# A change to a kernel

A Trainium2 kernel in Tile. Each change is traced through the code before it is run; then its result is given, and at the end why.

## The inputs

From the reference program:

~~~python
D_MODEL = 1024
BATCH = 1
SEQ = 256
DEPTH = 2
PLE_DIM = 256
N_MIXERS = 2
D_FF = 2816
FFN_HALF = 0.5
MLA_HEADS = 16
MLA_Q_RANK = 512
MLA_KV_RANK = 256
MLA_NOPE = 64
MLA_ROPE = 32
MLA_V = 64
ROPE_THETA = 10000.0
FOX_HEADS = 16
FOX_HEAD_DIM = 64
Q_BLOCK = 128
EPS = 1e-6
N_MLA_LAYERS = (DEPTH + N_MIXERS - 1) // N_MIXERS
N_FOX_LAYERS = DEPTH // N_MIXERS
DEPTH_2 = 1
CHUNK = 64
CONV_A_GROUPS = 8
CONV_A_GROUP_DIM = D_MODEL // 16
CONV_A_DIM = CONV_A_GROUPS * CONV_A_GROUP_DIM
CONV_A_WIDTH = 3
DN_HEADS = 4
DN_HEAD_DIM = D_MODEL // 8
DN_DIM = DN_HEADS * DN_HEAD_DIM
DN_CONV_WIDTH = 4
MIX_DIM = CONV_A_DIM + DN_DIM
IN_PROJ_DIM = 3 * CONV_A_DIM + 4 * DN_DIM + 2 * DN_HEADS
N_GROUPS = 4
EXPERTS_PER_GROUP = 8
N_EXPERTS = N_GROUPS * EXPERTS_PER_GROUP
TOP_K = 2
EXPERT_FF = D_MODEL // 2
MOE_BLOCK = 128
_drawn_inputs = setup_inputs
def setup_inputs(seed=0):
    out = dict(first_inputs(seed))
    for name, value in second_inputs(seed + 1).items():
        if name != "x":
            out[name + "_2"] = value
    return out
def setup_inputs(seed=0):
    import zlib
    import numpy as np
    out = dict(_drawn_inputs(seed))
    spreads = {}
    factors = {'dn_norm_g_2': 3.085, 'conv_a_norm_g_2': 2.703, 'ffn_norm_g_2': 2.696}
    for name, (base, spread) in spreads.items():
        noise = np.random.default_rng([zlib.crc32(name.encode()), seed]).standard_normal(out[name].shape)
        drawn = base * np.exp(spread * noise) if base else spread * noise
        out[name] = __import__('jax').numpy.asarray(drawn.astype(out[name].dtype))
    for name, factor in factors.items():
        out[name] = (out[name] * factor).astype(out[name].dtype)
    return out
~~~

## The kernel

This version passes the check below. Parts that the changes do not touch are left out, as marked.

~~~python
from contextlib import ExitStack
import numpy as np
import concourse.bass as bass
import concourse.tile as tile
from concourse import mybir
F32 = mybir.dt.float32
F32R = mybir.dt.float32r
BF16 = mybir.dt.bfloat16
I32 = mybir.dt.int32
AF = mybir.ActivationFunctionType
ALU = mybir.AluOpType
AX = mybir.AxisListType
PSUM = bass.MemoryType.PSUM
P = 128
T = 256
KD = 8
NFF = 22
EPS = 1e-6
CAP = 64
NWS = 4
MORE = (9, 3)
NEG = -1.0e30
_GV = [
# ... lines 24 to 28 left out
_RV = [("qrope", 32), ("krope", 32), ("bf", 16), ("dt", 4), ("alog", 4), ("invf", 16)]
_CV = [("ident", 128), ("ones", 128), ("triu", 128), ("tris", 128), ("cmask", 128),
       ("iota", CAP), ("rev", 8), ("rev4", 4)]
_C2 = [("ninf", 128), ("pinf", 128), ("lv0", 128), ("lvt", 6 * 128), ("sel", 2)]
_SW = [("kpe", 32), ("fox", 16), ("ba", 8), ("rt", 36)]
def _offs(cols):
    d, o = {}, 0
    for n, w in cols:
        d[n] = (o, w)
        o += w
    return d, o
GV, NGV = _offs(_GV)
RV, NRV = _offs(_RV)
CV, NCV = _offs(_CV)
C2, NC2 = _offs(_C2)
SW, NSW = _offs(_SW)
SHAPE = {"in": (8, 256), "out": (2, 1024), "proj": (2, 1024), "gate": (8, 256), "z": (8, 256), "uq": (4, 384),
# ... lines 46 to 74 left out
    def __init__(self, parts, nk, cols):
        self.parts, self.half, self.cols = parts, nk // 2, cols
    def _get(self, k, which):
        j = k % self.half
        return self.parts[k // self.half][which][:, j * self.cols:(j + 1) * self.cols]
    def hi(self, k):
        return self._get(k, 0)
    def lo(self, k):
        return self._get(k, 1)
class Pairs:
    def __init__(self, hi, lo):
        self.h, self.l = hi, lo
    def hi(self, k):
        return self.h[k // 2][:, k % 2]
    def lo(self, k):
        return self.l[k // 2][:, k % 2]
def bc_mid(a, n):
    return a.rearrange("p (o x) -> p o x", o=1).broadcast_to([a.shape[0], n, a.shape[1]])
def bc_last(a, n):
    return a.rearrange("p (x o) -> p x o", o=1).broadcast_to([a.shape[0], a.shape[1], n])
class Builder:
    def __init__(self, ctx, tc, ins, outs, stop=None):
        self.ctx, self.tc, self.nc = ctx, tc, tc.nc
        self.ins, self.outs, self.stop = ins, outs, stop
        ep = ctx.enter_context
        self.cp = ep(tc.tile_pool(name="cp", bufs=1))
        self.pp = ep(tc.tile_pool(name="pp", bufs=1, space=PSUM))
        self.rings = []
        self.ring(6)
        self.plan = stream_plan()
        self.pos = 0
        self.n = 0
    def ring(self, n):
        pool = self.ctx.enter_context(self.tc.tile_pool(name=f"wr{len(self.rings)}", bufs=n, side="right"))
        self.rings.append((pool, n))
        self.order = [p for p, n in self.rings for _ in range(n)]
        self.at = -1
    def raw(self):
        self.at += 1
        return self.order[self.at % len(self.order)].tile([P, 2048], F32, tag="raw", name=self.nm("raw"))
    def open_dense(self):
        self.dense = ExitStack()
        ep, tc = self.dense.enter_context, self.tc
        self.xp = ep(tc.tile_pool(name="xp", bufs=1))
        self.ws = ep(tc.tile_pool(name="ws", bufs=NWS))
        self.sp = ep(tc.tile_pool(name="sp", bufs=2))
    def nm(self, s):
        self.n += 1
        return f"{s}{self.n}"
    def ps(self):
        return self.pp.tile([P, 512], F32, tag="b", name=self.nm("pb"), bufs=2)
    def psf(self):
        return self.pp.tile([P, 512], F32, tag="f", name=self.nm("pf"), bufs=2)
    def ps2(self):
        return self.pp.tile([P, 2, 512], F32, tag="a", name=self.nm("pa"), bufs=2)
    def load_consts(self):
        nc, cp = self.nc, self.cp
        self.gv = cp.tile([P, NGV], F32, name="gv")
        self.h = [cp.tile([P, 2, T], F32, name=f"h{i}") for i in range(4)]
        self.cv = cp.tile([P, NCV], F32, name="cv")
        self.rv = cp.tile([P, NRV], F32, name="rv")
        self.pos_i = cp.tile([P, 2], I32, name="pos_i")
# ... lines 137 to 144 left out
    def more_consts(self):
        nc, cp = self.nc, self.cp
        self.identb = cp.tile([P, P], BF16, name="identb")
        self.maskb = cp.tile([P, P], BF16, name="maskb")
        nc.vector.tensor_copy(self.identb, self.ident)
        nc.vector.tensor_copy(self.maskb, self.c("cmask"))
        raw = self.raw()
        nc.scalar.dma_start(raw[:, :KD * NSW], self.ins["smallw"])
        self.swhi, self.swlo = {}, {}
        for n, (o, wd) in SW.items():
            v = raw[:, KD * o:KD * (o + wd)].rearrange("p (k c) -> p k c", k=KD)
            if n == "rt":
                self.rw = cp.tile([P, KD, wd], F32, name="rw")
                o, w_ = GV["ffn2nd"]
                nc.vector.tensor_mul(self.rw, v, bc_last(self.gv[:, o:o + w_], wd))
            else:
                self.swhi[n] = self.xp.tile([P, KD, wd], F32R, name=f"swh_{n}")
                self.swlo[n] = self.xp.tile([P, KD, wd], F32R, name=f"swl_{n}")
                self.split(self.swhi[n], self.swlo[n], v)
    def c(self, n):
        o, w = CV[n]
        return self.cv[:, o:o + w]
    def g(self, n, i=0):
        o, w = GV[n]
        return self.gv[:, o + i:o + i + 1]
    def r(self, n):
        o, w = RV[n]
        return self.rv[:, o:o + w]
    def w(self, *key):
# ... lines 174 to 179 left out
        raw = self.raw()
        nc.sync.dma_start(raw[:, :n], self.ins["wall"][i][:, :n])
        parts = []
        for s in range(2):
            hi = self.ws.tile([P, 1024], F32R, tag="whi", name=self.nm("whi"))
            lo = self.ws.tile([P, 1024], F32R, tag="wlo", name=self.nm("wlo"))
# ... lines 186 to 191 left out
    def on_pool(self, key, s):
        f, _, kind, i = key
        if kind in ("uq", "ukv"):
            return i > 0
        if kind == "qkv":
            return i > 2
        return kind == "wo" and s == 1 or f == "blk2" and kind not in ("dq", "wo") and s == 1
    def split(self, hi, lo, src, gain=None):
        nc = self.nc
        if gain is None:
            nc.scalar.copy(hi, src)
            nc.vector.tensor_tensor(lo, src, hi.bitcast(F32), ALU.subtract)
        else:
            nc.scalar.activation(hi, src, AF.Copy, scale=gain)
            nc.vector.scalar_tensor_tensor(lo, src, gain, hi.bitcast(F32), ALU.mult, ALU.subtract)
    def tri(self, out, a, b, first, last, skip=False):
        nc = self.nc
        kw = dict(skip_group_check=skip)
        nc.tensor.matmul(out, a[0], b[0], start=first, stop=False, **kw)
        nc.tensor.matmul(out, a[0], b[1], start=False, stop=False, **kw)
        nc.tensor.matmul(out, a[1], b[0], start=False, stop=last, **kw)
    def rsqrt(self, pool, src, inv, tag, mult=None):
        nc = self.nc
        n = src.shape[1]
        t = [pool.tile([P, n], F32, tag=f"{tag}{i}", name=self.nm(tag)) for i in range(3)]
        m, r, u = t
        nc.vector.tensor_scalar(m, src, inv, EPS, ALU.mult, ALU.add)
        nc.vector.tensor_single_scalar(u.bitcast(I32), m.bitcast(I32), 1, ALU.logical_shift_right)
        nc.vector.tensor_scalar(r.bitcast(I32), u.bitcast(I32), -1, 0x5F3759DF, ALU.mult, ALU.add)
        for _ in range(3):
            nc.vector.tensor_mul(u, r, r)
            nc.vector.scalar_tensor_tensor(u, u, -0.5, m, ALU.mult, ALU.mult)
            nc.vector.scalar_tensor_tensor(r, u, 1.5, r, ALU.add, ALU.mult)
        if mult is not None:
            nc.vector.tensor_scalar(r, r, mult, None, ALU.mult)
        return r
    def tok_bc(self, out, col):
        self.nc.tensor.matmul(out, col.broadcast_to([P, P]), self.ident, start=True, stop=True)
    def xtiles(self):
        hi = [self.xp.tile([P, 2, T], F32R, tag=f"xh{i}", name=self.nm("xh")) for i in range(4)]
        lo = [self.xp.tile([P, 2, T], F32R, tag=f"xl{i}", name=self.nm("xl")) for i in range(4)]
        return Pairs(hi, lo)
    def prep(self, gname, bc=True):
        nc = self.nc
        X = self.xtiles()
        for k in range(KD):
            self.split(X.hi(k), X.lo(k), self.h[k // 2][:, k % 2], self.g(gname, k))
        acc = self.sp.tile([P, 512], F32, tag="sqa", name=self.nm("sqa"), bufs=1)
        for i in range(4):
# ... lines 241 to 244 left out
            sq = self.sp.tile([P, 512], F32, tag="sq", name=self.nm("sq"))
# ... lines 246 to 248 left out
        rT = self.tok_rstd([acc], 1.0 / 1024)
# ... lines 250 to 254 left out
        rB = self.sp.tile([P, T], F32, tag="rB", name=self.nm("rB"))
        nc.scalar.copy(rB, pb[:, :T])
        return X, rB, rT
    def tok_rstd(self, ss, inv):
        nc = self.nc
        pt = self.ps()
        for i, a in enumerate(ss):
            for t in range(2):
                nc.tensor.matmul(pt[:, 2 * i + t:2 * i + t + 1], a[:, t * P:(t + 1) * P], self.ones[:, :1],
                                 start=True, stop=True)
        return self.rsqrt(self.sp, pt[:, :2 * len(ss)], inv, "rT")
    def proj(self, jobs, nk, outer=False):
        if outer:
            for k in range(nk):
                for out, a, b, opens in jobs:
                    self.tri(out, a(k), b(k), k == 0 and opens, k == nk - 1, skip=True)
        else:
            for out, a, b, _ in jobs:
                for k in range(nk):
                    self.tri(out, a(k), b(k), k == 0, k == nk - 1)
    def ws_jobs(self, out, w, X, k0=0, cols=(0, 1), opens=True):
        jobs = []
        for n, s in enumerate(cols):
            c = slice(s * P, (s + 1) * P)
            jobs.append((out[:, n * T:(n + 1) * T], lambda k, c=c: (w.hi(k)[:, c], w.lo(k)[:, c]),
                         lambda k: (X.hi(k0 + k), X.lo(k0 + k)), opens and n == 0))
        return jobs
    def xs_job(self, out, w, X, t, c=None, k0=0, wk0=0, opens=True):
        ts = slice(t * P, (t + 1) * P)
        c = slice(None) if c is None else c
        return (out, lambda k: (X.hi(k0 + k)[:, ts], X.lo(k0 + k)[:, ts]),
                lambda k: (w.hi(wk0 + k)[:, c], w.lo(wk0 + k)[:, c]), opens)
    def small(self, n, X):
        wd = SW[n][1]
        pt = self.ps()
        hi, lo = self.swhi[n], self.swlo[n]
        for t in range(2):
            ts = slice(t * P, (t + 1) * P)
            for k in range(KD):
                self.tri(pt[:, t * wd:(t + 1) * wd], (X.hi(k)[:, ts], X.lo(k)[:, ts]), (hi[:, k], lo[:, k]),
                         k == 0, k == KD - 1)
        return pt[:, :2 * wd].rearrange("p (t c) -> p t c", t=2)
    def add_h(self, i, ps, scale=1.0):
        h = self.h[i].rearrange("p k t -> p (k t)")
        if scale == 1.0:
            self.nc.vector.tensor_add(h, ps, h)
        else:
            self.nc.vector.scalar_tensor_tensor(h, ps, scale, h, ALU.mult, ALU.add)
    def ffn(self, f, l):
        with self.tc.tile_pool(name="fp", bufs=2) as fp:
            self.ffn_(fp, f, l)
    def ffn_(self, fp, f, l):
        nc = self.nc
        X, rB, _ = self.prep(f"{f}_{l}")
# ... lines 309 to 311 left out
        def out_pair(j):
            w = self.w(f, l, "out", j)
            ahi, alo = acts.pop(j)
            last = j == half - 1
            order = [(d, s) for d in range(KD) for s in range(2)] if last else [(d, s) for s in range(2) for d in range(KD)]
            for d, s in order:
                c = slice(d * P, (d + 1) * P)
                ts = slice(s * T, (s + 1) * T)
                self.tri(acc[d // 2][:, (d % 2) * T:(d % 2 + 1) * T], (w.hi(s)[:, c], w.lo(s)[:, c]),
                         (ahi[:, ts], alo[:, ts]), j == 0 and s == 0 and d % 2 == 0, last and s == 1, skip=True)
                if last and s == 1 and d % 2 == 1:
                    self.add_h(d // 2, acc[d // 2], 0.5)
        for j in range(half):
# ... lines 325 to 331 left out
            tt = fp.tile([P, 4, T], F32, tag="tt", name=self.nm("tt"))
# ... lines 333 to 335 left out
            ahi = fp.tile([P, 512], F32R, tag="ahi", name=self.nm("ahi"), bufs=4)
            alo = fp.tile([P, 512], F32R, tag="alo", name=self.nm("alo"), bufs=4)
# ... lines 338 to 343 left out
    def ple_load(self, pool, l):
        raw = self.raw()
        self.nc.scalar.dma_start(raw[:, :512], self.ins["pT"][l])
        hi = pool.tile([P, 2, T], F32R, tag="phi", name=self.nm("phi"))
        lo = pool.tile([P, 2, T], F32R, tag="plo", name=self.nm("plo"))
        self.split(hi.rearrange("p k t -> p (k t)"), lo.rearrange("p k t -> p (k t)"), raw[:, :512])
        self.XP = Pairs([hi], [lo])
    def ple(self, l):
        with self.tc.tile_pool(name="fp", bufs=2) as fp:
            self.ple_(fp, l)
    def ple_(self, fp, l):
        nc = self.nc
        w = self.w("ple", l, "proj", 0)
        pps = fp.tile([P, 4, 512], F32, tag="pps", name=self.nm("pps"), bufs=1)
# ... lines 358 to 362 left out
        X, rB, _ = self.prep(f"ple_{l}")
        for i in range(4):
            o = self.psf()
            self.proj(self.ws_jobs(o, self.w("ple", l, "gate", i), X), KD, outer=i == 0)
            a = fp.tile([P, 512], F32, tag="pa", name=self.nm("pa"))
# ... lines 368 to 371 left out
    def attn_qk(self, pool, q, aug=None, scale=None):
        nc = self.nc
        kw = dict(skip_group_check=True)
        S = self.ps2()
# ... lines 376 to 388 left out
        mx = pool.tile([P, 2, 2], F32, tag="mx", name=self.nm("mx"))
        nb = pool.tile([P, 2, 2], F32, tag="nb", name=self.nm("nb"))
        rs = pool.tile([P, 2, 2], F32, tag="rs", name=self.nm("rs"))
# ... lines 392 to 398 left out
        p = pool.tile([P, 2, 3 * P], F32, tag="pr", name=self.nm("pr"))
# ... lines 400 to 408 left out
    def attn_pv(self, pool, p, v, o):
        nc = self.nc
        pT = pool.tile([P, 2, 3 * P], F32, tag="pT", name=self.nm("pT"))
# ... lines 412 to 439 left out
    def wo(self, key, X, hf, dh):
        w = self.w(key, 0, "wo", 2 * hf + dh)
        for i in range(2):
            o = self.psf()
            self.proj(self.ws_jobs(o, w, X, k0=4 * hf, cols=(2 * i, 2 * i + 1)), 4)
            self.add_h(2 * dh + i, o)
    def rope(self, pool, x, nh):
        nc = self.nc
        t = [pool.tile([P, 2, nh, 16], F32, tag=f"ro{nh}_{i}", name=self.nm("ro")) for i in range(4)]
        cb, sb = [a.rearrange("p t (o f) -> p t o f", o=1).broadcast_to([P, 2, nh, 16]) for a in (self.cos, self.sin)]
        x1, x2 = x[:, :, :, 0:16], x[:, :, :, 16:32]
        nc.vector.tensor_mul(t[0], x1, cb)
        nc.vector.tensor_mul(t[1], x2, sb)
        nc.vector.tensor_mul(t[2], x1, sb)
        nc.vector.tensor_mul(t[3], x2, cb)
        nc.vector.tensor_sub(x1, t[0], t[1])
        nc.vector.tensor_add(x2, t[2], t[3])
    def angles(self):
        nc, cp = self.nc, self.cp
        posf = cp.tile([P, 2], F32, name="posf")
        nc.vector.tensor_copy(posf, self.pos_i)
        ang = cp.tile([P, 2, 16], F32, name="ang")
# ... lines 462 to 471 left out
        for nme, shift in (("sin", 0.0), ("cos", 0.25)):
            k = cp.tile([P, 2, 16], F32, name=f"k_{nme}")
            y = cp.tile([P, 2, 16], F32, name=f"y_{nme}")
# ... lines 475 to 487 left out
    def mla(self):
        nc, tc = self.nc, self.tc
        with tc.tile_pool(name="mla", bufs=2) as mp, tc.tile_pool(name="mla1", bufs=1) as m1:
# ... lines 491 to 496 left out
            C = Pairs([m1.tile([P, 2, T], F32R, name=f"czh{i}") for i in range(3)],
                      [m1.tile([P, 2, T], F32R, name=f"czl{i}") for i in range(3)])
            sq = mp.tile([P, 6, T], F32, tag="big", name=self.nm("sqz"), bufs=1)
# ... lines 500 to 505 left out
            rl = m1.tile([P, 4], F32, name="rl")
            kpe = m1.tile([P, 2, 1, 32], F32, name="kpe")
            sp1 = m1.tile([P, 2], F32, name="sp1")
            def latent_norms():
# ... lines 510 to 518 left out
                r2 = m1.tile([P, 2], F32, name="r2")
                ms = m1.tile([P, 4], F32, name="ms")
# ... lines 521 to 525 left out
            def shared_key():
                for t in range(2):
                    nc.scalar.activation(kpe[:, t, 0], pk[:, t], AF.Copy, scale=rT[:, t:t + 1])
                    s3 = mp.tile([P, 32], F32, tag="s3", name=self.nm("s3"))
                    nc.scalar.activation(s3, kpe[:, t, 0], AF.Square, accum_out=sp1[:, t:t + 1])
                nc.vector.tensor_mul(kpe[:, :, 0], kpe[:, :, 0], bc_mid(self.r("krope"), 2))
                self.rope(m1, kpe, 1)
            O = self.xtiles()
            G = {}
            wkv = {}
            def proj_q(g):
# ... lines 537 to 539 left out
                q = mp.tile([P, 2, 4, 96], F32, tag="q", name=self.nm("q"), bufs=3)
# ... lines 541 to 548 left out
            def proj_kv(g):
                k_ = mp.tile([P, 2, 4, 96], F32, tag="k", name=self.nm("k"), bufs=3)
                v = mp.tile([P, 2, 256], F32, tag="v", name=self.nm("v"), bufs=3)
                for t in range(2):
                    o = self.psf()
                    self.proj([self.xs_job(o, wkv[g // 2], C, t, k0=4, wk0=2 * (g % 2))], 2)
                    nc.scalar.activation(k_[:, t, :, 0:64], o[:, 0:256].rearrange("p (h d) -> p h d", h=4), AF.Copy,
                                         scale=rl[:, 2 + t:3 + t])
                    nc.scalar.activation(v[:, t], o[:, 256:512], AF.Copy, scale=rl[:, 2 + t:3 + t])
                G[g] += [k_, v]
            def norms(g):
                q, k_, _ = G[g]
                sq = mp.tile([P, 6, T], F32, tag="big", name=self.nm("sqh"), bufs=1).rearrange("p a b -> p (a b)")
                sq1 = sq[:, 0:768].rearrange("p (t h d) -> p t h d", t=2, h=4)
                sq2 = sq[:, 768:1280].rearrange("p (t h d) -> p t h d", t=2, h=4)
                ss = mp.tile([P, 2, 2, 4], F32, tag="ss", name=self.nm("ss"))
# ... lines 565 to 571 left out
                rq = mp.tile([P, 2, 4], F32, tag="rq", name=self.nm("rq"), bufs=3)
# ... lines 573 to 580 left out
            def trans(g):
                tr = []
                for src, gn in ((G[g][0], "mlaq"), (G[g][1], "mlak")):
                    d = mp.tile([96, 4, T], F32, tag=gn + "T", name=self.nm(gn))
# ... lines 585 to 597 left out
            def qk(p):
                g, jj = p // 2, p % 2
                tr = G[g][4]
                return self.attn_qk(mp, [(tr[0][:, 2 * jj + j], tr[1][:, 2 * jj + j]) for j in range(2)],
                                    scale=G[g][3][:, :, 2 * jj:2 * jj + 2])
            def pv(p, pr):
                v, jj = G[p // 2][2], p % 2
                self.attn_pv(mp, pr, lambda j, t: v[:, t, (2 * jj + j) * 64:(2 * jj + j + 1) * 64], (O.hi(p), O.lo(p)))
            def fill(p, place):
                g = p // 2
                if place == 0:
                    if g + 2 < 4:
                        (proj_q, proj_kv)[p % 2](g + 2)
                    if p % 2 == 1 and g + 1 < 4:
                        trans(g + 1)
                elif p % 2 == 1 and g + 2 < 4:
                    norms(g + 2)
# ... lines 615 to 623 left out
    def fox(self):
        nc, tc = self.nc, self.tc
        with tc.tile_pool(name="fox", bufs=2) as mp, tc.tile_pool(name="fox1", bufs=1) as m1, \
                tc.tile_pool(name="foxd", bufs=1, space=bass.MemoryType.DRAM) as dp:
            X, _, rT = self.prep("mix_1", bc=False)
            cd = dp.tile([4, 16, T], F32, name="cd")
            aug = m1.tile([P, 2, 4, T], F32R, name="aug")
            nc.gpsimd.memset(aug.bitcast(F32), 1.0)
            def decay():
                pf = self.small("fox", X)
                f = m1.tile([P, 2, 16], F32, name="ff")
                fa = m1.tile([P, 2, 16], F32, name="ffa")
# ... lines 636 to 645 left out
                rows = [m1.tile([16, T], F32R, name=n) for n in ("chi", "clo", "nhi", "nlo")]
# ... lines 647 to 655 left out
            O = Pairs([m1.tile([P, 2, T], F32R, name=f"foh{i}") for i in range(4)],
                      [m1.tile([P, 2, T], F32R, name=f"fol{i}") for i in range(4)])
            G = {}
            def group(g):
                G[g] = {"qk": mp.tile([P, 2, 2, 4, 64], F32, tag="qk", name=self.nm("qk"), bufs=3),
                        "v": mp.tile([P, 2, 256], F32, tag="v", name=self.nm("v"), bufs=3)}
            def job(g, n):
                o = self.ps2()[:, 0] if g + n == 0 else self.psf()
                w = self.w("fox", 0, "qkv", 3 * g + n)
                return o, [self.xs_job(o[:, t * T:(t + 1) * T], w, X, t, opens=t == 0) for t in range(2)]
            def evac(g, n, o):
                for t in range(2):
                    dst = G[g]["v"][:, t] if n == 2 else G[g]["qk"][:, n, t].rearrange("p h d -> p (h d)")
                    nc.scalar.activation(dst, o[:, t * T:(t + 1) * T], AF.Copy, scale=rT[:, t:t + 1])
            def project(g, n, outer=False):
                if g not in G:
                    group(g)
                o, j = job(g, n)
                self.proj(j, KD, outer)
                evac(g, n, o)
            def norms(g):
                sq = mp.tile([P, 16, 64], F32, tag="big", name=self.nm("sqh"))
                q16 = G[g]["qk"].rearrange("p a t h d -> p (a t h) d")
                ss = mp.tile([P, 16], F32, tag="ss", name=self.nm("ss"))
                nc.scalar.activation(sq, q16, AF.Square)
                nc.vector.tensor_reduce(ss, sq, AX.X, ALU.add)
                rr = self.rsqrt(mp, ss, 1.0 / 64, "hr")
                nc.vector.tensor_scalar(rr[:, 0:8], rr[:, 0:8], 64.0 ** -0.5, None, ALU.mult)
                nc.vector.tensor_mul(q16, q16, bc_last(rr, 64))
            def trans(g):
                tr = []
                for n, gn in ((0, "foxq"), (1, "foxk")):
                    d = mp.tile([P, 2, T], F32, tag=gn + "T", name=self.nm(gn))
# ... lines 689 to 700 left out
            def qk(p):
                g, jj = p // 2, p % 2
                tr = G[g]["tr"]
                rows = slice(32 * g, 32 * g + 4)
                return self.attn_qk(mp, [(tr[0][j * 64:(j + 1) * 64, jj], tr[1][j * 64:(j + 1) * 64, jj]) for j in range(2)],
                                    aug=lambda j: (aug[rows, 0, 2 * jj + j], aug[rows, 1, 2 * jj + j]))
            def pv(p, pr):
                v, jj = G[p // 2]["v"], p % 2
                self.attn_pv(mp, pr, lambda j, t: v[:, t, (2 * jj + j) * 64:(2 * jj + j + 1) * 64], (O.hi(p), O.lo(p)))
# ... lines 710 to 733 left out
    def blk2(self):
        nc, tc = self.nc, self.tc
        Y = None
        with tc.tile_pool(name="b2", bufs=2) as mp, tc.tile_pool(name="b21", bufs=1) as m1:
            c2 = m1.tile([P, NC2], F32, name="c2")
# ... lines 739 to 741 left out
            PAD = 3
            def h4(a):
                return a.rearrange("p (h k) -> p h k", h=4)
            def m512(n):
                return m1.tile([P, 512], F32, tag=n, name=n)
            def sm(n, w_=8):
                return m1.tile([P, w_], F32, name=n)
            def project(n, evac, outer=False):
                for i in range(2):
                    o = self.psf()
                    self.proj(self.ws_jobs(o, self.w("blk2", 0, n, i), X), KD, outer=outer and i == 0)
                    evac(i, o.rearrange("p (s t) -> p s t", s=2))
            def scaled(n, dst, outer=False):
                project(n, lambda i, o: nc.vector.tensor_mul(dst[:, 2 * i:2 * i + 2], o, bc_mid(rB, 2)), outer)
            def t4(a):
                return a.rearrange("p i (s t) -> p (i s) t", s=2)
            def padded(n, outer=False):
                cb = mp.tile([P, 4, PAD + T], F32, tag="cb", name=self.nm("cb"))
                nc.vector.memset(cb[:, :, 0:PAD], 0.0)
                scaled(n, cb[:, :, PAD:], outer)
                return cb
            def conv(y, cb, gname, k, first, stride):
                off = PAD + 1 - k
                for f in range(4):
                    nc.scalar.activation(y[:, f], cb[:, f, off:off + T], AF.Copy, scale=self.g(gname, first + f))
                    for j in range(1, k):
                        nc.vector.scalar_tensor_tensor(y[:, f], cb[:, f, off + j:off + j + T],
                                                       self.g(gname, stride * j + first + f), y[:, f], ALU.mult, ALU.add)
            def norm_cols(y, sel, ncol, inv, mult=None):
                pt = self.ps()
                for f in range(4):
                    for t in range(2):
                        c = (f * 2 + t) * ncol
                        nc.tensor.matmul(pt[:, c:c + ncol], y[:, f, t * P:(t + 1) * P], sel, start=True, stop=True)
                return self.rsqrt(mp, pt[:, :8 * ncol], inv, f"nc{ncol}", mult)
            def norm_bc(r):
                pb = self.ps2()
                pf = pb.rearrange("p i t -> p (i t)")
                for c in range(8):
                    self.tok_bc(pf[:, c * P:(c + 1) * P], r[:, c:c + 1])
                return t4(pb)
            def sq4():
                return m1.tile([P, 4, T], F32, tag="sq4", name=self.nm("sq4"))
            def front(ti, n, outer=False):
                cb = padded(n, outer)
                y = m1.tile([P, 4, T], F32, tag=n, name=n)
                conv(y, cb, "dnconv", 4, 4 * ti, 12)
                nc.scalar.activation(y, y, AF.Silu)
                if n == "dv":
                    return y, None
                sq = sq4()
                nc.scalar.activation(sq, y, AF.Square)
                return y, sq
            def normed(y, sq, mult):
                r = norm_cols(sq, self.ones[:, :1], 1, 1.0, mult)
                nc.vector.tensor_mul(y, y, norm_bc(r))
# ... lines 798 to 800 left out
            for t in range(2):
                ts = slice(4 * t, 4 * t + 4)
                nc.vector.tensor_scalar(beta[:, ts], pb[:, t, 0:4], rT[:, t:t + 1], None, ALU.mult)
                nc.vector.scalar_tensor_tensor(al[:, ts], pb[:, t, 4:8], rT[:, t:t + 1], self.r("dt"), ALU.mult, ALU.add)
            normed(qT, sqq, 128.0 ** -0.5)
            kT, sqk = front(1, "dk")
            nc.vector.scalar_tensor_tensor(ab, al, -1.0, al, ALU.mult, ALU.max)
            nc.scalar.activation(ab, ab, AF.Exp, scale=-1.0)
            nc.scalar.activation(beta, beta, AF.Exp, scale=-1.0)
            nc.scalar.activation(ea, self.r("alog"), AF.Exp)
            nc.scalar.activation(ab, ab, AF.Ln, bias=1.0)
            nc.vector.tensor_scalar(beta, beta, 1.0, None, ALU.add)
            nc.vector.reciprocal(beta, beta)
            nc.vector.scalar_tensor_tensor(al, al, 0.0, ab, ALU.max, ALU.add)
            nc.vector.scalar_tensor_tensor(al.rearrange("p (t h) -> p t h", t=2), al.rearrange("p (t h) -> p t h", t=2),
                                           -1.0, bc_mid(ea, 2), ALU.mult, ALU.mult)
            pg = self.ps()
            nc.tensor.matmul(pg[:, :8], self.c("triu"), al, start=True, stop=True)
            gc, eg, kd = sm("gc"), sm("eg", 4), sm("kd", 4)
            nc.vector.tensor_copy(gc, pg[:, :8])
            normed(kT, sqk, None)
            dec, decT = [m512("dec0"), m512("dec1")], [m512("decT0"), m512("decT1")]
            egb = m512("egb")
            for t in range(2):
                G = self.ps()
# ... lines 826 to 838 left out
            for t in range(2):
                nc.scalar.activation(decT[t], decT[t], AF.Exp)
                nc.scalar.activation(dec[t], dec[t], AF.Exp, scale=-1.0)
            inT, XX = decT, [m1.tile([P, 2, 512], F32, name=f"XX{t}") for t in range(2)]
            L = dec
# ... lines 844 to 858 left out
            for t in range(2):
                l0 = mp.tile([P, 512], F32, tag="P2", name=self.nm("l0"))
# ... lines 861 to 866 left out
            for l in range(1, 7):
                for t in range(2):
# ... lines 869 to 872 left out
                    P2 = mp.tile([P, 512], F32, tag="P2", name=self.nm("P2"))
# ... lines 874 to 885 left out
            XT = [XX[t][:, 1] for t in range(2)]
# ... lines 887 to 898 left out
            nc.vector.tensor_mul(h4(qd), qT[:, :, P:T], h4(egb))
            be = sm("be", 4)
            nc.vector.tensor_mul(be, beta[:, 4:8], eg)
            def per_head(f):
                o = self.ps()
                for h in range(4):
                    hs = slice(h * P, (h + 1) * P)
                    a, b = f(h, hs)
                    nc.tensor.matmul(o[:, hs], a, b, start=True, stop=True)
                return o
            vn0, S1 = [m1.tile([P, 512], F32, tag=f"dec{i}", name=n) for i, n in enumerate(("vn0", "S1"))]
            r1 = m1.tile([P, 512], F32, tag="egb", name="r1")
            vn1 = m1.tile([P, 512], F32, tag="kdec", name="vn1")
# ... lines 912 to 917 left out
            ah = m1.tile([P, 4, T], F32, name="ah")
# ... lines 919 to 921 left out
            ya = m1.tile([P, 4, T], F32, name="ya")
# ... lines 923 to 925 left out
            sz = m1.tile([P, 4, T], F32, tag="dq", name="sz")
            scaled("dz", sz)
            nc.scalar.activation(sz, sz, AF.Silu)
            sq = sq4()
            nc.scalar.activation(sq, ya, AF.Square)
            r = norm_cols(sq, cc["sel"], 2, 1.0 / 64)
            ex = m1.tile([P, 16, 64], F32, tag="sq4", name="ex")
# ... lines 933 to 939 left out
            Y = self.xtiles()
            for k in range(4):
                self.split(Y.hi(k), Y.lo(k), ya[:, k], self.g("convag", k))
            yb = m1.tile([P, 4, T], F32, tag="dv", name="yb")
            sq = sq4()
            for i in range(2):
# ... lines 946 to 954 left out
                pv = po.rearrange("p (s t) -> p s t", s=2)
                nc.scalar.activation(sq[:, 2 * i:2 * i + 2], pv, AF.Square)
                nc.vector.tensor_mul(yb[:, 2 * i:2 * i + 2], pv, sz[:, 2 * i:2 * i + 2])
            r = norm_cols(sq, self.ones[:, :1], 1, 1.0 / 128)
# ... lines 959 to 964 left out
    def moe(self):
        nc, tc = self.nc, self.tc
        with tc.tile_pool(name="moe", bufs=2) as mp, tc.tile_pool(name="moe1", bufs=1) as m1:
            def sm(shape, n):
                return m1.tile(shape, F32, name=n)
            gb = self.raw()
            nc.scalar.dma_start(gb[:, :1024], self.ins["gb"][:, 0:1024])
            self.ring(MORE[1])
            pl = self.ps2()[:, 0, 0:72].rearrange("p (t c) -> p t c", t=2)
# ... lines 974 to 978 left out
            for hf in range(2):
                for t in range(2):
# ... lines 981 to 984 left out
                    pts.append((t, hf, pt))
            ht = {}
            hg = m1.tile([P, 2, 1024], F32, name="hg")
            ssh = sm([P, 2, 2], "ssh")
            for t, hf, pt in pts:
                d = ht[t, hf] = self.h[2 * t + hf].rearrange("p k t -> p (k t)")
                nc.scalar.copy(d, pt)
            lg = sm([P, 2, 36], "lg")
            nc.vector.tensor_copy(lg, pl)
            def bl(a, n):
                return a.rearrange("p (t o) -> p t o", o=1).broadcast_to(list(a.shape) + [n])
# ... lines 996 to 998 left out
            def first_max(src, n, rev, pre):
                m, oh, mi = sm([P, 2], pre + "m"), sm([P, 2, n], pre + "oh"), sm([P, 2], pre + "mi")
                nc.vector.tensor_reduce(m, src, AX.X, ALU.max)
                nc.vector.tensor_tensor(oh, src, bl(m, n), ALU.is_equal)
                nc.vector.tensor_mul(oh, oh, rev)
                nc.vector.tensor_reduce(mi, oh, AX.X, ALU.max)
                nc.vector.tensor_tensor(oh, rev, bl(mi, n), ALU.is_equal)
                return m, oh
            gm, goh = first_max(gl, 4, rev4, "g")
            gob = goh.rearrange("p t (g o) -> p t g o", o=1).broadcast_to([P, 2, 4, 8])
            sel, el = sm([P, 2, 4, 8], "sel"), sm([P, 2, 8], "el")
            nc.vector.tensor_mul(sel, el4, gob)
            nc.vector.tensor_reduce(el, sel.rearrange("p t g e -> p t e g"), AX.X, ALU.add)
            m1_, oh1 = first_max(el, 8, rev8, "e1")
            e2 = sm([P, 2, 8], "e2")
            nc.vector.scalar_tensor_tensor(e2, oh1, NEG, el, ALU.mult, ALU.add)
            m2_, oh2 = first_max(e2, 8, rev8, "e2")
            me, M = sm([P, 2, 8], "me"), sm([P, 2, 4, 8], "M")
            nc.vector.tensor_add(me, oh1, oh2)
            def eb(a):
                return a.rearrange("p t (o e) -> p t o e", o=1).broadcast_to([P, 2, 4, 8])
# ... lines 1020 to 1024 left out
            nc.tensor.matmul(pr[:, 32:64], self.c("tris"), Mf[:, 1], start=False, stop=True)
            rk = sm([P, 2, 32], "rk")
            nc.vector.scalar_tensor_tensor(rk, pr[:, :64].rearrange("p (t e) -> p t e", t=2), 1.0, Mf, ALU.add, ALU.mult)
            nc.vector.tensor_scalar(rk, rk, -1.0, None, ALU.add)
            for t, hf, _ in pts:
                nc.vector.tensor_mul(hg[:, t, hf * 512:(hf + 1) * 512], ht[t, hf], gb[:, hf * 512:(hf + 1) * 512])
            for t, hf, _ in pts:
                sq = mp.tile([P, 512], F32, tag="ea", name=self.nm("msq"))
                nc.scalar.activation(sq, ht[t, hf], AF.Square, accum_out=ssh[:, t, hf:hf + 1])
            ms = sm([P, 2], "ms")
            nc.vector.tensor_add(ms, ssh[:, :, 0], ssh[:, :, 1])
            rT = self.rsqrt(m1, ms, 1.0 / 1024, "mrT")
            ge, gp = sm([P, 2, 4], "ge"), sm([P, 2], "gp")
            nc.vector.tensor_sub(ge, gl, bl(gm, 4))
            x2, g1, g2 = sm([P, 2], "x2"), sm([P, 2], "g1"), sm([P, 2], "g2")
            nc.vector.tensor_sub(x2, m2_, m1_)
            nc.vector.tensor_mul(x2, x2, rT)
            nc.scalar.activation(x2, x2, AF.Exp)
            for t in range(2):
                nc.scalar.activation(ge[:, t], ge[:, t], AF.Exp, scale=rT[:, t:t + 1], accum_out=gp[:, t:t + 1])
            nc.vector.scalar_tensor_tensor(g1, x2, 1.0, gp, ALU.add, ALU.mult)
            nc.vector.reciprocal(g1, g1)
            nc.vector.tensor_mul(g2, g1, x2)
            ga, GA = sm([P, 2, 8], "ga"), sm([P, 2, 4, 8], "GA")
            nc.vector.tensor_mul(oh1, oh1, bl(g1, 8))
            nc.vector.tensor_mul(oh2, oh2, bl(g2, 8))
            nc.vector.tensor_add(ga, oh1, oh2)
            nc.vector.tensor_mul(GA, gob, eb(ga))
            GAf = GA.rearrange("p t g e -> p t (g e)")
            mx, m0, mi = sm([P, 1], "ovm"), sm([1, 1], "ovs"), m1.tile([1, 1], I32, name="ovi")
            nc.vector.tensor_reduce(mx, rk.rearrange("p t e -> p (t e)"), AX.X, ALU.max)
            pt = self.ps()
            nc.tensor.transpose(pt[:1, :P], mx, self.ident)
            nc.vector.tensor_reduce(m0, pt[:1, :P], AX.X, ALU.max)
            nc.vector.tensor_copy(mi, m0)
            top = nc.values_load(mi[0:1, 0:1], min_val=-1, max_val=T)
            iota = self.c("iota")
            loads, cur = [(e, kk) for pr_ in range(16) for kk in range(6) for e in (2 * pr_, 2 * pr_ + 1)], {}
            ahead = len(self.order) - 4
            def load(i):
                while len(cur) < min(len(loads), i + ahead):
                    e, kk = loads[len(cur)]
                    raw = self.raw()
                    nc.sync.dma_start(raw, self.ins["eall"][e * 6 + kk])
                    cur[len(cur)] = raw
                return cur[i]
            def gather(p):
                oh = mp.tile([P, 2, 2 * CAP], F32, tag="oh", name=self.nm("oh"))
                og = mp.tile([P, 2, 2 * CAP], F32, tag="og", name=self.nm("og"))
                for t in range(2):
                    for e in range(2):
                        c, sl = slice(2 * p + e, 2 * p + e + 1), slice(e * CAP, (e + 1) * CAP)
                        nc.vector.tensor_scalar(oh[:, t, sl], iota, rk[:, t, c], rT[:, t:t + 1], ALU.is_equal, ALU.mult)
                        nc.vector.tensor_scalar(og[:, t, sl], iota, rk[:, t, c], GAf[:, t, c], ALU.is_equal, ALU.mult)
                xe = mp.tile([P, KD, 2 * CAP], F32, tag="xe", name=self.nm("xe"))
                for hf in range(2):
                    px = (self.ps, self.psf)[hf]()
                    for k in range(4):
                        for t in range(2):
                            nc.tensor.matmul(px[:, k * P:(k + 1) * P], hg[:, t, (4 * hf + k) * P:(4 * hf + k + 1) * P],
                                             oh[:, t], start=t == 0, stop=t == 1)
                    d = xe[:, 4 * hf:4 * hf + 4].rearrange("p k s -> p (k s)")
                    if hf == 0:
                        nc.scalar.copy(d, px)
                    else:
                        nc.vector.tensor_copy(d, px)
                pw = self.ps()
                for t in range(2):
                    nc.tensor.transpose(pw[:, t * P:(t + 1) * P], og[:, t], self.ident)
                gw = mp.tile([P, T], F32, tag="gw", name=self.nm("gw"))
                nc.vector.tensor_copy(gw, pw[:, :T])
                return xe, gw
            def halves(i, e, s, q):
                return cur[i + e][:, s * 1024 + q * 512:s * 1024 + (q + 1) * 512]
            nxt = gather(0)
            for p in range(16):
                xe, gw = nxt
                c0 = 12 * p
                pgu = self.ps2()
                for kk in range(4):
                    load(c0 + 2 * kk + 1)
                    for s in range(2):
                        k = 2 * kk + s
                        for q in range(2):
                            for e in range(2):
                                nc.tensor.matmul(pgu[e * 64:(e + 1) * 64, q], xe[:, k, e * CAP:(e + 1) * CAP],
                                                 halves(c0 + 2 * kk, e, s, q), start=k == 0, stop=k == KD - 1)
                a = mp.tile([P, 512], F32, tag="ea", name=self.nm("ea"))
                nc.scalar.activation(a, pgu[:, 0], AF.Silu)
                nc.vector.tensor_mul(a, a, pgu[:, 1])
                if p < 15:
                    nxt = gather(p + 1)
                pt = self.psf()
                for k in range(4):
                    nc.tensor.transpose(pt[:, k * P:(k + 1) * P], a[:, k * P:(k + 1) * P], self.ident)
                aT = mp.tile([P, 512], F32, tag="eaT", name=self.nm("eaT"))
                nc.vector.tensor_copy(aT, pt)
                py = self.ps2()
                for kk in range(2):
                    load(c0 + 8 + 2 * kk + 1)
                    for s in range(2):
                        k = 2 * kk + s
                        for q in range(2):
                            for e in range(2):
                                nc.tensor.matmul(py[e * 64:(e + 1) * 64, q], aT[:, k * P + e * 64:k * P + (e + 1) * 64],
                                                 halves(c0 + 8 + 2 * kk, e, s, q), start=k == 0, stop=k == 3)
                for q in range(2):
                    y = mp.tile([P, 512], F32, tag="ey", name=self.nm("ey"))
                    nc.scalar.copy(y, py[:, q])
                    for t in range(2):
                        pc = (self.ps, self.psf)[t]()
                        nc.tensor.matmul(pc, gw[:, t * P:(t + 1) * P], y, start=True, stop=True)
                        nc.vector.tensor_add(ht[t, q], pc, ht[t, q])
            self.overflow(top, m1, mp, rk, GAf, hg, rT, ht)
            fg = self.raw()
            nc.sync.dma_start(fg[:, :1024], self.ins["gb"][:, 1024:2048])
            sf = sm([P, 2, 2], "sf")
            og = [[mp.tile([P, 512], F32, tag=n, name=self.nm("fo")) for n in ("ey", "eaT")] for _ in range(2)]
            for q in range(2):
                for t in range(2):
                    sq = mp.tile([P, 512], F32, tag="ea", name=self.nm("fsq"))
                    nc.scalar.activation(sq, ht[t, q], AF.Square, accum_out=sf[:, t, q:q + 1])
            for t in range(2):
                nc.gpsimd.tensor_tensor(og[t][1], ht[t, 1], fg[:, 512:1024], ALU.mult)
            ms = sm([P, 2], "fms")
            nc.vector.tensor_add(ms, sf[:, :, 0], sf[:, :, 1])
            r = self.rsqrt(m1, ms, 1.0 / 1024, "frT")
            for t in range(2):
                nc.vector.scalar_tensor_tensor(og[t][0], ht[t, 0], r[:, t:t + 1], fg[:, 0:512], ALU.mult, ALU.mult)
                nc.scalar.activation(og[t][1], og[t][1], AF.Copy, scale=r[:, t:t + 1])
                for q in range(2):
                    (nc.sync, nc.scalar)[q].dma_start(self.outs["out"][t * P:(t + 1) * P, q * 512:(q + 1) * 512], og[t][q])
    def overflow(self, top, m1, mp, rk, GAf, hg, rT, ht):
        nc, tc = self.nc, self.tc
        with tc.If(top >= CAP):
            ov = m1.tile([P, 2, 32], F32, name="ovg")
            nc.vector.tensor_scalar(ov, rk, float(CAP), None, ALU.is_ge)
            nc.vector.tensor_mul(ov, ov, GAf)
            hT = []
            for t in range(2):
                x = mp.tile([P, KD, P], F32, tag="xe", name=self.nm("ohT"))
                for hf in range(2):
                    hn = mp.tile([P, 512], F32, tag="ea", name=self.nm("ohn"))
                    nc.vector.tensor_scalar(hn, hg[:, t, hf * 512:(hf + 1) * 512], rT[:, t:t + 1], None, ALU.mult)
                    pt = self.ps()
                    for k in range(4):
                        nc.tensor.transpose(pt[:, k * P:(k + 1) * P], hn[:, k * P:(k + 1) * P], self.ident)
                    nc.vector.tensor_copy(x[:, 4 * hf:4 * hf + 4].rearrange("p k t -> p (k t)"), pt)
                hT.append(x)
            with tc.For_i(0, 32, 1) as e:
                def load(kk):
                    raw = self.raw()
                    nc.sync.dma_start(raw.rearrange("p (o c) -> p o c", o=1),
                                      self.ins["eall"][bass.ds(e * 6 + kk, 1)].rearrange("o p c -> p o c"))
                    return raw
                pgu = [self.ps2() for _ in range(2)]
                for kk in range(4):
                    raw = load(kk)
                    for s in range(2):
                        k = 2 * kk + s
                        for t in range(2):
                            for q in range(2):
                                nc.tensor.matmul(pgu[t][:, q], hT[t][:, k],
                                                 raw[:, s * 1024 + q * 512:s * 1024 + (q + 1) * 512],
                                                 start=k == 0, stop=k == KD - 1)
                aT = []
                for t in range(2):
                    a = mp.tile([P, 512], F32, tag="ea", name=self.nm("oa"))
                    nc.scalar.activation(a, pgu[t][:, 0], AF.Silu)
                    nc.vector.tensor_mul(a, a, pgu[t][:, 1])
                    pt = self.ps()
                    for k in range(4):
                        nc.tensor.transpose(pt[:, k * P:(k + 1) * P], a[:, k * P:(k + 1) * P], self.ident)
                    b = mp.tile([P, 512], F32, tag="eaT", name=self.nm("oaT"))
                    nc.vector.tensor_copy(b, pt)
                    aT.append(b)
                py = [self.ps2() for _ in range(2)]
                for kk in range(2):
                    raw = load(4 + kk)
                    for s in range(2):
                        k = 2 * kk + s
                        for t in range(2):
                            for q in range(2):
                                nc.tensor.matmul(py[t][:, q], aT[t][:, k * P:(k + 1) * P],
                                                 raw[:, s * 1024 + q * 512:s * 1024 + (q + 1) * 512],
                                                 start=k == 0, stop=k == 3)
                for t in range(2):
                    for q in range(2):
                        d = ht[t, q]
                        nc.vector.scalar_tensor_tensor(d, py[t][:, q], ov[:, t, bass.ds(e, 1)], d, ALU.mult, ALU.add)
    def run(self):
# ... lines 1216 to 1218 left out
        def stage(name, fn, *a):
            fn(*a)
            if self.stop == name:
                for i in range(4):
                    nc.sync.dma_start(self.outs["dbg"][:, 2 * i:2 * i + 2], self.h[i])
                self.dense.close()
                return True
            return False
        for l in range(2):
# ... lines 1228 to 1234 left out
            with self.tc.tile_pool(name="ph", bufs=1) as ph:
# ... lines 1236 to 1244 left out
def _f(a):
    return np.asarray(a)
def _kt(w):
    k, n = w.shape
    return w.reshape(k // P, P, n).transpose(1, 0, 2)
def pack(I):
    A = {}
# ... lines 1252 to 1258 left out
    def col(v):
        return v.reshape(-1, P).T
    gq, gk = _f(I["mla_g_qn"])[0], _f(I["mla_g_kn"])[0]
    one = np.ones(64, np.float32)
    gv = {"qlat": col(_f(I["mla_g_q_lat"])[0]), "kvlat": col(_f(I["mla_g_kv_lat"])[0]),
          "mlaq": cat([gq[:64], one])[:, None], "mlak": cat([gk[:64], one])[:, None],
          "foxq": np.tile(_f(I["fox_g_qn"])[0], 2)[:, None], "foxk": np.tile(_f(I["fox_g_kn"])[0], 2)[:, None],
# ... lines 1266 to 1277 left out
    rv = {"qrope": gq[64:], "krope": gk[64:], "bf": _f(I["fox_b_f"])[0], "dt": _f(I["dn_dt_bias_2"])[0],
          "alog": _f(I["dn_a_log_2"])[0], "invf": invf}
    A["gb"] = np.ascontiguousarray(np.broadcast_to(cat([_f(I["ffn_norm_g_2"])[0], _f(I["final_norm_g_2"])])[None], (P, 2048)))
    A["rv"] = np.ascontiguousarray(np.broadcast_to(cat([rv[n] for n, _ in _RV])[None], (P, NRV)))
    i = np.arange(P)
# ... lines 1283 to 1300 left out
    plan = stream_plan()
    wall = np.empty((len(plan), P, 2048), np.float32)
    for n, (f, l, kind, i) in enumerate(plan):
        if kind == "in":
# ... lines 1305 to 1343 left out
def kernel(**inputs):
# ... lines 1345 to 1348 left out
    ins = {n: nc.dram_tensor(f"in_{n}", a.shape, mybir.dt.from_np(a.dtype), kind="ExternalInput").ap()
           for n, a in arrays.items()}
    outs = {"out": nc.dram_tensor("out_0", (T, 1024), F32, kind="ExternalOutput").ap()}
    with tile.TileContext(nc) as tc:
        with ExitStack() as ctx:
            Builder(ctx, tc, ins, outs).run()
    r = run_bass_kernel_spmd(nc, [{f"in_{n}": a for n, a in arrays.items()}], core_ids=[0])
    return r.results[0]["out_0"].reshape(1, T, 1024)
~~~

## The check

Each version is built for the chip and then run in the instruction-level simulator with its race detector on. The run must end, and the outputs must be finite and agree with the reference within bounds. A version can fail by a data race, a semaphore race, a deadlock, NaN or inf, wrong values, a read of memory that it has not written, or a refusal by the build. The simulator fills memory that was never written with NaN and refuses most reads of bytes that still belong to an earlier tile. Tile gives a tile its slot at its first write; tiles of one tag take their slots in the order in which the code first writes them, while other ready work may be reordered; a deadlock over slots is found when the kernel is built.

## Change 1, to the kernel above

~~~diff
--- before.py
+++ after.py
@@ -1060,7 +1060,7 @@
             top = nc.values_load(mi[0:1, 0:1], min_val=-1, max_val=T)
             iota = self.c("iota")
             loads, cur = [(e, kk) for pr_ in range(16) for kk in range(6) for e in (2 * pr_, 2 * pr_ + 1)], {}
-            ahead = len(self.order) - 4
+            ahead = 14
             def load(i):
                 while len(cur) < min(len(loads), i + ahead):
                     e, kk = loads[len(cur)]
@@ -1096,10 +1096,17 @@
                 return xe, gw
             def halves(i, e, s, q):
                 return cur[i + e][:, s * 1024 + q * 512:s * 1024 + (q + 1) * 512]
+            fg = hg.rearrange("p t d -> p (t d)")
+            sf = sm([P, 2, 2], "sf")
             nxt = gather(0)
             for p in range(16):
                 xe, gw = nxt
                 c0 = 12 * p
+                if p == 15:
+                    load(c0)
+                    assert len(cur) == len(loads) and len(self.order) >= 18
+                    self.overflow(top, m1, mp, rk, GAf, hg, rT, ht)
+                    nc.scalar.dma_start(fg[:, 0:1024], self.ins["gb"][:, 1024:2048])
                 pgu = self.ps2()
                 for kk in range(4):
                     load(c0 + 2 * kk + 1)
@@ -1135,25 +1142,19 @@
                         pc = (self.ps, self.psf)[t]()
                         nc.tensor.matmul(pc, gw[:, t * P:(t + 1) * P], y, start=True, stop=True)
                         nc.vector.tensor_add(ht[t, q], pc, ht[t, q])
-            self.overflow(top, m1, mp, rk, GAf, hg, rT, ht)
-            fg = self.raw()
-            nc.sync.dma_start(fg[:, :1024], self.ins["gb"][:, 1024:2048])
-            sf = sm([P, 2, 2], "sf")
-            og = [[mp.tile([P, 512], F32, tag=n, name=self.nm("fo")) for n in ("ey", "eaT")] for _ in range(2)]
-            for q in range(2):
-                for t in range(2):
-                    sq = mp.tile([P, 512], F32, tag="ea", name=self.nm("fsq"))
-                    nc.scalar.activation(sq, ht[t, q], AF.Square, accum_out=sf[:, t, q:q + 1])
-            for t in range(2):
-                nc.gpsimd.tensor_tensor(og[t][1], ht[t, 1], fg[:, 512:1024], ALU.mult)
+                        if p == 15:
+                            sq = mp.tile([P, 512], F32, tag="ea", name=self.nm("fsq"))
+                            nc.scalar.activation(sq, ht[t, q], AF.Square, accum_out=sf[:, t, q:q + 1])
+                            if q == 1:
+                                nc.gpsimd.tensor_tensor(ht[t, 1], ht[t, 1], fg[:, 512:1024], ALU.mult)
             ms = sm([P, 2], "fms")
             nc.vector.tensor_add(ms, sf[:, :, 0], sf[:, :, 1])
             r = self.rsqrt(m1, ms, 1.0 / 1024, "frT")
             for t in range(2):
-                nc.vector.scalar_tensor_tensor(og[t][0], ht[t, 0], r[:, t:t + 1], fg[:, 0:512], ALU.mult, ALU.mult)
-                nc.scalar.activation(og[t][1], og[t][1], AF.Copy, scale=r[:, t:t + 1])
+                nc.vector.scalar_tensor_tensor(ht[t, 0], ht[t, 0], r[:, t:t + 1], fg[:, 0:512], ALU.mult, ALU.mult)
+                nc.scalar.activation(ht[t, 1], ht[t, 1], AF.Copy, scale=r[:, t:t + 1])
                 for q in range(2):
-                    (nc.sync, nc.scalar)[q].dma_start(self.outs["out"][t * P:(t + 1) * P, q * 512:(q + 1) * 512], og[t][q])
+                    (nc.sync, nc.scalar)[q].dma_start(self.outs["out"][t * P:(t + 1) * P, q * 512:(q + 1) * 512], ht[t, q])
     def overflow(self, top, m1, mp, rk, GAf, hg, rT, ht):
         nc, tc = self.nc, self.tc
         with tc.If(top >= CAP):
~~~

### Trace

1. The hunks, in order.
   - Hunk 1: `ahead = len(self.order) - 4` becomes `ahead = 14`. It touches the prefetch depth over the `raw` rings.
   - Hunk 2: adds `fg`, a flat view of `hg`, and moves `sf` up. At `p == 15`, before `pgu`, it adds `load(c0)`, an assert, the call of `self.overflow(...)`, and a DMA of 1024 columns into `fg`. This touches `raw` slots, the `mp` tags `xe`, `ea` and `eaT`, the PSUM tags `b` and `a`, `ht` and `hg`.
   - Hunk 3: removes the late overflow call, the `raw` tile for `fg` and the `og` tiles. It moves the squares into the `p == 15` trip, and scales and stores `ht` in place.

2. Prefetch depth. The printed rings are `self.ring(6)` and `self.ring(MORE[1])`, with `MORE = (9, 3)`. The call using `MORE[0]` would be in a part that is left out. If it is there, `len(self.order)` is 6 + 9 + 3 = 18, and 18 - 4 = 14, the same number as before. The assert's `>= 18` agrees with that sum. The constant alters nothing under that count.

3. Does `load(c0)` at p = 15 disturb the stream? At p = 14, c0 = 168.
   - The last call there is `load(168 + 8 + 2 + 1)` = `load(179)`, which fills up to min(192, 193) = 192.
   - `load(180)` therefore finds `len(cur)` at 192 and creates nothing, and `len(cur) == len(loads)` holds.

4. Do the overflow's weights overwrite the weights of p = 15? Still to be read are `cur[180]` to `cur[191]`, 12 tiles.
   - `ring` sets `self.at = -1`. If no `raw()` is hidden between that and the first load, load i sits at position i mod 18.
   - The loop body is traced once and calls `load(kk)` 4 times and `load(4 + kk)` 2 times, 6 raws numbered 192 to 197. 192 mod 18 = 12, so they take positions 12 to 17.
   - Positions 12 to 14 belong to the 9-slot pool and 15 to 17 to the 3-slot pool.
   - Loads 174 to 179 held those positions, and they are read by p = 14's `halves(c0 + 8 + 2 * kk, ...)`, which precede the overflow in program order.
   - 12 live plus 6 new is 18. The `raw` ring closes exactly.

5. The same question for each `mp` tag in the overflow. The pool is `tc.tile_pool(name="moe", bufs=2)`, so each tag without its own `bufs` has 2 slots.
   - `ea`: `hn` is dead after its four transposes, and p = 14's `a` is dead after its transposes. Inside the loop each `a` dies after its transposes. At p = 15 `a` is created only after the overflow. No tile stays held.
   - `eaT`: `aT` of p = 14 is read last by p = 14's `py` matmuls. The overflow's two `b` tiles fit in 2 slots, and p = 15's `aT` comes later.
   - `xe`: followed in the next step.

6. Tag `xe` by hand. `gather(p)` creates `xe = mp.tile([P, KD, 2 * CAP], F32, tag="xe", ...)`.
   - p = 0: `gather(0)` made xe0 before the loop. In the trip, after the gate matmuls, `nxt = gather(1)` writes xe1. Two slots hold xe0 and xe1, and xe0 is free by then.
   - Middle trip p = 7: xe7 is read by the gate matmuls, then `gather(8)` writes xe8 into the slot of xe6. Never more than two are needed.
   - p = 14: xe14 is read by `pgu`, then `if p < 15: nxt = gather(p + 1)` writes xe15 into the slot of xe13.
   - p = 15: `xe, gw = nxt` gives xe15. Its readers are `nc.tensor.matmul(pgu[e * 64:(e + 1) * 64, q], xe[:, k, e * CAP:(e + 1) * CAP], ...)`, written after the new overflow call.
   - Within the overflow, `for t in range(2): x = mp.tile([P, KD, P], F32, tag="xe", ...)` followed by `hT.append(x)` makes two tiles. Both are read in the loop by `hT[t][:, k]`, so both must be live together.
   - Slots: x(t=0) is first written by its `tensor_copy` and takes the slot of xe14, which is released. x(t=1) needs a second slot, and the only other one holds xe15. The demand is xe15 + x0 + x1 = 3 tiles on 2 slots.

7. Can something free a slot in time?
   - Release of xe15 needs all its accessors, which include the p = 15 gate matmuls. Could those be scheduled ahead of the `If`? They write `pgu = self.ps2()`, PSUM tag `a`, whose first write comes in code order after the overflow's four `ps2()` tiles, and those are written inside the loop.
   - The contents of that control-flow block are scheduled as one unit.
   - Release of x0 needs the matmuls in `tc.For_i(0, 32, 1)`, which also wait for x1 because the `t` loop reads both.
   - So x1's first write waits for xe15's release, xe15's release waits for matmuls behind the `If`, and the `If` cannot finish without x1. That is a cycle.
   - In the earlier version the call stood after trip 15, when xe15 was dead and both slots were free. The move created the cycle.

8. Does it depend on the routing data? `with tc.If(top >= CAP)` is evaluated at run time, but its body is traced and given slots whenever the kernel is built. A `top` below 64 does not avoid it.

9. PSUM in the moved overflow. Tag `a` has 2 buffers. `pgu` takes two `ps2()` and `py` takes two after `pgu` has been read by the activation and multiply. At the call no tile of tag `a` is live, since `pgu` of p = 15 is requested after it. Tag `b` is used one tile at a time. This place is clean.

10. `fg` in the bytes of `hg`. `hg` is [P, 2, 1024], and `fg[:, 0:1024]` is `hg[:, 0]`, 4096 bytes per partition.
    - Earlier readers are the gathers, up to `gather(15)`, and the overflow's `hn`, all before the DMA in program order. No gather follows because of `if p < 15`.
    - The DMA's source has 1024 columns, 1024 to 2047, of `gb`, which is 2048 wide. Shapes agree, and Tile tracks the write after read through the tile.

11. In-place tail.
    - `sq` reads `ht[t, q]` after the `tensor_add`. The `gpsimd.tensor_tensor` then overwrites `ht[t, 1]`, with SBUF operands only, so GpSimd's lack of PSUM access is not an issue.
    - Every column of `sf` is written: t 0 to 1, q 0 to 1.
    - `ht[t, 0]` is scaled by `r` and `fg[:, 0:512]`, and `ht[t, 1]` by `fg[:, 512:1024]` and then `r`. The values match the earlier formula, and overflow additions before those of p = 15 change only summation order.

12. Weighing. Ring, PSUM, `fg` reuse and tail all close. The `xe` tag does not: three tiles that must coexist share two slots, with the release of one placed after the block that needs it. This is certain on every schedule and is met while slots are assigned, before any value is computed. The forecast is a deadlock over slots found by the build.

Verdict before the run: it deadlocks (chance of passing: 4 in 100).

### Result

The version deadlocked.

~~~text
DeadlockException: Deadlock detected!
Tile ohT2248_16450 (needed by I-16446, BassTileConditionalBlock from kernel.py::1160) is waiting for a slot of tag 'xe' of pool 'moe' (bufs=2); only 1 of that tag's slots is held (by xe2231_16374), but this control-flow block can't start until as many are free as its body uses.
If the tiles on a line above must be live at the same time, raise bufs= for their tag or give some of them another tag.
  line 1353, in kernel: with tile.TileContext(nc) as tc:
~~~

## Trying a fix

Steps 6 and 7 found it: `xe2231` is the held slot of tag `xe`, and `ohT2248` needs one of the two that the block must find free under `bufs=2`. The repair writes the last `xe` after the overflow, at no cost in space.

~~~diff
--- before.py
+++ after.py
@@ -1101,5 +1101,4 @@
             nxt = gather(0)
             for p in range(16):
-                xe, gw = nxt
                 c0 = 12 * p
                 if p == 15:
@@ -1107,5 +1106,7 @@
                     assert len(cur) == len(loads) and len(self.order) >= 18
                     self.overflow(top, m1, mp, rk, GAf, hg, rT, ht)
+                    nxt = gather(p)
                     nc.scalar.dma_start(fg[:, 0:1024], self.ins["gb"][:, 1024:2048])
+                xe, gw = nxt
                 pgu = self.ps2()
                 for kk in range(4):
@@ -1120,5 +1121,5 @@
                 nc.scalar.activation(a, pgu[:, 0], AF.Silu)
                 nc.vector.tensor_mul(a, a, pgu[:, 1])
-                if p < 15:
+                if p < 14:
                     nxt = gather(p + 1)
                 pt = self.psf()
~~~

At the block only `xe` of trip 14 precedes, and its readers stand before it, so both slots come free. `gather(15)` still runs once, before the DMA overwrites `hg`. No tile is added. The `raw` rings remain the main risk: 12 live weights plus 6 new ones fill 18 slots, with 3 free in each of the two later pools if no hidden `raw()` shifts them. A second deadlock there is possible but unlikely. Chance of passing: 86 in 100.

The patched version passed the check.

The run confirms that the deadlock is gone and that `raw` and the other tags fit around the moved block; the patched version was not run on a chip. The try is wrong that only `xe` of trip 14 precedes the block: those of trips 0 to 13 do too, but their readers also stand before it, so the conclusion holds. The patch cures the fault for the check. It gives up the overlap of the last gather with trip 14's second half: `gather(15)` now waits behind the overflow block. The 18 slots of `raw` rest on a left-out `ring` call, which the forecast hedges only in part. No hunk was tested alone.

## Why change 1 failed

The rule comes from the message: a control-flow block starts only when as many slots of a tag are free as its body uses for tiles that it first writes. A tile already written for readers behind the block keeps its slot until they have run. Before the change the overflow stood after trip 15, when the gate matmuls had already read the last `xe` and both slots could come free.

On a chip. The build stops while the instructions are being ordered, so no program exists and nothing reaches a chip.

The trace in hindsight. The forecast was right. Steps 6 and 7 decided it.

Step 6 is false in "takes the slot of xe14": by the message the block never starts, so neither overflow tile gets a slot; two must be free first.

Step 4 is false in saying loads "174 to 179" are read by `halves(c0 + 8 + 2 * kk, ...)`. With c0 = 168 that call reads 176 to 179; 174 and 175 are read by the gate's `halves(c0 + 2 * kk, ...)`. Its conclusion stands.

Step 2's 18 rested on a left-out `ring` call. The patched version keeps the assert, the `fg` reuse and the in-place tail, and passes. For the check that settles that the rings hold at least 18 slots and that the reuse and the tail are sound; that there are exactly 18, as step 2 counts, it does not show.

To carry over. When a control-flow block comes to stand between a tile's first write and its readers, as in a software-pipelined loop, count per tag the tiles already written that the block does not use and whose readers cannot run ahead of the block, plus as many slots as its body uses, against `bufs`. Once the block has started, tiles of a tag that die inside the body can share a slot, as the overflow's `ea` tiles do. By the message, as many slots as the body uses for tiles that it first writes must be free before the block starts.
